# A change to a kernel

A Trainium2 kernel in raw Bass. Each change is traced through the code before it is run; then its result is given, and at the end why.

## The inputs

From the reference program:

~~~python
D_MODEL = 1024
BATCH = 1
SEQ = 256
DEPTH = 2
CHUNK = 64
Q_BLOCK = 128
NORM_EPS = 1e-6
D_RNN = D_MODEL
LRU_BLOCKS = 16
LRU_BLOCK_DIM = D_RNN // LRU_BLOCKS
CONV_WIDTH = 4
LRU_C = 8.0
DIFF_HEADS = 8
DIFF_HEAD_DIM = D_MODEL // DIFF_HEADS // 2
DIFF_WIDTH = DIFF_HEADS * 2 * DIFF_HEAD_DIM
SWA_Q_HEADS = 16
SWA_KV_HEADS = 2
SWA_HEAD_DIM = 64
SWA_GROUP = SWA_Q_HEADS // SWA_KV_HEADS
WINDOW = 128
WINDOW_CHUNKS = WINDOW // CHUNK
REL_BUCKETS = 32
REL_MAX_DISTANCE = 1024
N_ATTN_HEADS = DIFF_HEADS + SWA_Q_HEADS
N_BRANCHES = 3
PEER_HEADS = 8
PEER_N_KEYS = 128
PEER_N_EXPERTS = PEER_N_KEYS * PEER_N_KEYS
PEER_TOPK = 16
PEER_D_KEY = 256
PEER_HALF = PEER_D_KEY // 2
PEER_BLOCK = 128
SPLITS = (D_RNN, D_RNN, DIFF_WIDTH, DIFF_WIDTH, DIFF_WIDTH,
          SWA_Q_HEADS * SWA_HEAD_DIM, SWA_KV_HEADS * SWA_HEAD_DIM, SWA_KV_HEADS * SWA_HEAD_DIM)
D_IN_PROJ = sum(SPLITS)
kernel_name = "hybrid_lru_diffattn_swa_peer_block"
~~~

The reference program's inputs, by name, type and shape:

~~~text
x: float32 [1, 256, 1024]
rel_bias: float32 [32, 24]
final_norm_g: float32 [1024]
norm_mix_g: float32 [2, 1024]
w_in: float32 [2, 1024, 6400]
conv_w: float32 [2, 4, 1024]
conv_b: float32 [2, 1024]
lru_wx: float32 [2, 16, 64, 64]
lru_bx: float32 [2, 16, 64]
lru_wa: float32 [2, 16, 64, 64]
lru_ba: float32 [2, 16, 64]
lru_a_param: float32 [2, 1024]
diff_lambda: float32 [2, 4, 64]
diff_subln_g: float32 [2, 128]
swa_sinks: float32 [2, 16]
w_gate: float32 [2, 1024, 3072]
b_gate: float32 [2, 3072]
w_branch: float32 [2, 3, 1024, 1024]
w_out: float32 [2, 1024, 1024]
norm_ffn_g: float32 [2, 1024]
peer_wq: float32 [2, 1024, 2048]
peer_subkeys: float32 [2, 8, 2, 128, 128]
peer_u: float32 [2, 16384, 1024]
peer_v: float32 [2, 16384, 1024]
~~~

## The kernel

This version passes the check below. Parts that the changes do not touch are left out, as marked.

~~~python
import concourse.bass as bass
from concourse import mybir
from contextlib import ExitStack
import numpy as np
F32 = mybir.dt.float32
F32R = mybir.dt.float32r
U32 = mybir.dt.uint32
I32 = mybir.dt.int32
BF16 = mybir.dt.bfloat16
ALU = mybir.AluOpType
ACT = mybir.ActivationFunctionType
AX = mybir.AxisListType.X
P = 128
DEPTH = 2
SEQ = 256
D = 1024
DC = D // P
TT = SEQ // P
# ... lines 19 to 22 left out
N_OWN = 32
# ... lines 24 to 26 left out
KEYS = 128
# ... lines 28 to 35 left out
N_OUT = 8
N_WQ = 16
N_U = KEYS
N_V = KEYS
T_LRUX, T_LRUG, T_DQ, T_DK, T_DV, T_SQ, T_SK, T_SV = 0, 8, 16, 24, 32, 40, 48, 49
MIX_BLOCKS = N_IN + N_GATE + N_BRANCH + N_OUT
PEER_BLOCKS = N_WQ + N_U + N_V
LAYER_PAIRS = (MIX_BLOCKS + PEER_BLOCKS) // 2
V_MIXG, V_CONVW, V_CONVB, V_BX, V_BA, V_APAR, V_BGATE, V_FFNG, V_SUBLN, N_VEC = 0, 8, 40, 48, 56, 64, 72, 96, 104, 105
C_ID, C_IOTA, C_ROW, C_LANE, N_CST, C_SQUARE, C_REP, N_CST_ALL = 0, 128, 256, 257, 258, 258, 1282, 1410
N_FEAT = 8
N_DENSE = SEQ - N_OWN
# ... lines 48 to 70 left out
        self.sem, self.base = sem, 0
class Place:
    first = 0
class Chain:
    def __init__(self, eng, sem):
        self.eng, self.sem = eng, sem
        self.base, self.turn, self.per, self.n = 0, None, 0, 0
# ... lines 78 to 85 left out
        self.base, self.turn, self.per, self.n = self.base + self.n, turn, per, 0
    def leave(self, turns):
        assert self.n == self.per, (self.n, self.per)
        self.base, self.turn, self.n = self.base + turns * self.per, None, 0
def blocks_loop(eng, first, count, body):
    fours = count // 4
    if fours:
        with eng.Fori(0, fours) as n:
            for i in range(4):
                body(n * 4 + i, n * 4 + (first + i), (first + i) % 4, n, i)
    for b in range(4 * fours, count):
        body(b, first + b, (first + b) % 4, None, b - 4 * fours)
def trunk(nc, stream, u_rows, ffn_g, vecs, cst, rel_bias, bucket_onehot, lam_consts, final_g, diff_lambda, sinks,
          lru_w, subkeys, x_in, out):
    top = ExitStack()
    def sb(stack, name, shape, dt=F32):
        return stack.enter_context(nc.sbuf_tensor(name, shape, dt))
    with top:
        def sem(name):
            return top.enter_context(nc.semaphore(name))
        flags, place = [], Place()
        def flag(name, mix=0, peer=0):
            f = Flag(sem(name))
            flags.append((f, mix, peer))
            return f
        def begin(layer, peer):
            place.first = layer * 2 * LAYER_PAIRS + (MIX_BLOCKS if peer else 0)
            for f, in_mix, in_peer in flags:
                f.base = layer * (in_mix + in_peer) + (in_mix if peer else 0)
        x = sb(top, "x", [P, TT, D])
        consts = sb(top, "consts", [P, N_CST])
        vecs_sb = sb(top, "vecs_sb", [P, DEPTH, N_VEC])
        raw = sb(top, "raw", [P, 2, 2, D])
        w_hi = sb(top, "w_hi", [P, 4, 512], F32R)
# ... lines 120 to 127 stand in the diff
        warm = sb(top, "warm", [P, 1])
        halfpow = sb(top, "halfpow", [P, 16])
        zeros = sb(top, "zeros", [P, 512])
        bank = [top.enter_context(nc.psum_tensor(f"bank{i}", [P, 512], F32)) for i in range(8)]
        ident = consts[:, C_ID:C_ID + P]
        iota = consts[:, C_IOTA:C_IOTA + P]
# ... lines 134 to 138 left out
        w_hi_done, w_parts, w_used = sem("w_hi_done"), sem("w_parts"), sem("w_used")
        s_act, s_dve, s_top = sem("s_act"), sem("s_dve"), sem("s_top")
        x_in_done = [sem(f"x_in{i}") for i in range(TT)]
        const_in, vec_in, rel_in, rel_mm, line_done, line_out, hankel_out = [sem(n) for n in ("const_in", "vec_in", "rel_in", "rel_mm", "line_done", "line_out", "hankel_out")]
        gain_in, out_done, stored = sem("gain_in"), sem("out_done"), sem("stored")
        up_read = flag("up_read", N_IN + N_GATE + N_BRANCH, N_WQ + N_U)
        a_hi_done, a_parts = flag("a_hi_done", N_OUT, N_V), flag("a_parts", N_OUT, N_V)
# ... lines 146 to 152 stand in the diff
        lru_xg, lru_exp, lru_u = flag("lru_xg", DC), flag("lru_exp", DC), flag("lru_u", DC)
        lru_sqrt, lru_done, lru_out = flag("lru_sqrt", DC), flag("lru_done", 1), flag("lru_out", DC)
        vt_done, vt_read = flag("vt_done", 1), flag("vt_read", 1)
        vn_read = flag("vn_read", 4)
        sk_turned = flag("sk_turned", 4 * 16)
        hank_in = [flag(f"hank_in{i}", 8 * 16) for i in range(2)]
# ... lines 159 to 168 left out
        cand_done, cand_in, cand_top = flag("cand_done", 0, N_ROUNDS), flag("cand_in", 0, TT * PEER_HEADS + N_ROUNDS), flag("cand_top", 0, TT * PEER_HEADS)
        soft_in, soft_out, routed = flag("soft_in", 0, N_ROUNDS), flag("soft_out", 0, N_ROUNDS), flag("routed", 0, 1)
        zeros_set, cleared = sem("zeros_set"), flag("cleared", 16 * 16)
        mass_done, scattered = flag("mass_done", 0, N_ROUNDS - 1), flag("scattered", 0, 16 * P)
        spread_in = [flag(f"spread_in{i}", 0, 8 * 16) for i in range(2)]
        spread_done = flag("spread_done", 0, 16)
        rt_done, picks_in = flag("rt_done", 0, 2), flag("picks_in", 0, 1)
        feat_done, feat_out, feat_in = flag("feat_done", 0, 1), flag("feat_out", 0, 16), flag("feat_in", 0, 2 * 16)
# ... lines 177 to 182 stand in the diff
        row_used, own_gelu = flag("row_used", 0, 2 * OWN_PICKS), flag("own_gelu", 0, 1)
        def load_pairs(sp, first, end):
            def load(p, slot):
                g = p + place.first // 2
                for o in range(2):
                    sp.wait_ge(w_parts, g * 4 + (2 * o + 2))
# ... lines 189 to 191 left out
            odd = (first + place.first // 2) % 2
# ... lines 193 to 201 left out
        def used(blk):
            return (blk + place.first) * 2 + 6
        def split_hi_half(act, b, r, k):
            blk, ring = b + place.first, (r + place.first) % 4
# ... lines 206 to 208 left out
            act.wait_ge(w_used, blk * 2 + (k + 1))
            act.activation(w_hi[:, (ring % 2) * 2 + k, :], raw[:, slot, sub, 512 * k:512 * k + 512], ACT.Copy).then_inc(w_hi_done, 1)
# ... lines 211 to 213 left out
        def split_half(dve, b, r, k):
            blk, ring = b + place.first, (r + place.first) % 4
# ... lines 216 to 218 left out
            dve.tensor_tensor(w_lo[:, q, :], raw[:, slot, sub, 512 * k:512 * k + 512], w_hi[:, q, :].bitcast(F32), ALU.subtract).then_inc(w_parts, 1)
# ... lines 220 to 222 left out
        def up_half(pe, b, ring, k, ps, rhs_hi, rhs_lo, gated=False):
# ... lines 224 to 226 left out
            pe.wait_ge(w_parts, (b + place.first) * 2 + (k + 9))
            for c in range(4):
                if gated:
                    pe.wait_ge(h_done.sem, h_done.base + 4 * k + c + 1)
                hi, lo = w_hi[:, q, P * c:P * c + P], w_lo[:, q, P * c:P * c + P]
                first, last = k == 0 and c == 0, k == 1 and c == 3
                pe.matmul(ps, hi, rhs_hi(4 * k + c), start=first, stop=False)
                pe.matmul(ps, hi, rhs_lo(4 * k + c), start=False, stop=False)
                ins = pe.matmul(ps, lo, rhs_hi(4 * k + c), start=False, stop=last)
            ins.then_inc(w_used, 1)
        def up_block(pe, b, ring, ps, rhs_hi, rhs_lo, gated=False):
            for k in range(2):
                up_half(pe, b, ring, k, ps, rhs_hi, rhs_lo, gated)
        def down_part(pe, ring, acc, t, k, first, last, cols):
            a, q = ring % 2, (ring % 2) * 2 + k
            hi, lo = a_hi[:, a, cols[t]], a_lo[:, a, cols[t]]
            ps = acc[2 * t + k][:, :]
            pe.matmul(ps, hi, w_hi[:, q, :], start=first, stop=False)
            pe.matmul(ps, hi, w_lo[:, q, :], start=False, stop=False)
            return pe.matmul(ps, lo, w_hi[:, q, :], start=False, stop=last)
        def down_block(pe, b, ring, k_blk, acc, first, cols):
            blk = b + place.first
            pe.wait_ge(a_parts.sem, k_blk + (a_parts.base + 1))
            for k in range(2):
                pe.wait_ge(w_parts, blk * 2 + (k + 9))
# ... lines 252 to 257 stand in the diff
            pe.wait_ge(w_parts, blk * 2 + 10)
            for t in range(TT):
                for k in range(2):
                    down_part(pe, ring, acc, t, k, False, True, cols).then_inc(acc_done.sem, 1)
            pe.wait_ge(acc_done.sem, acc_done.base + 2 * TT)
            pe.sem_inc(w_used, 2)
        def table_of(act, ch, func):
            ch(act.activation(warm[:], halfpow[:, 0:1], func))
        def wait_x(eng, start, t, k):
            if start:
                eng.wait_ge(x_in_done[t], 16)
            else:
                eng.wait_ge(x_done.sem, x_done.base - 2 * TT + 2 * t + k + 1)
        MIX_COLS = (slice(0, P), slice(P, 2 * P))
        PEER_COLS = (slice(P, 2 * P), slice(0, P))
        def norm_squares(act, start, junk):
            for t in range(TT):
                for k in range(2):
                    wait_x(act, start, t, k)
                    act.activation(junk[:, 4 * t + 2 * k:4 * t + 2 * k + 2, :].rearrange("p a b -> p (a b)"), x[:, t, 512 * k:512 * k + 512], ACT.Square, scale=1.0 / 32, accum_out=ss[:, t, k:k + 1]).then_inc(sq_done.sem, 1)
        def norm_rstd(dve, t):
            dve.wait_ge(sq_done.sem, sq_done.base + 2 * t + 2)
            dve.scalar_tensor_tensor(out=ms[:, t:t + 1], in0=ss[:, t, 0:1], scalar=EPS, in1=ss[:, t, 1:2], op0=ALU.add, op1=ALU.add).then_inc(ms_done.sem, 1)
            dve.wait_ge(rstd_done.sem, rstd_done.base + t + 1)
        def norm_pool(pool):
            for t in range(TT):
                pool.wait_ge(ms_done.sem, ms_done.base + t + 1)
                pool.tensor_tensor(rstd[:, t:t + 1], ms[:, t:t + 1], halfpow[:, 0:1], ALU.pow).then_inc(rstd_done.sem, 1)
        def norm_diag(dve, diag):
            for t in range(TT):
                norm_rstd(dve, t)
                dve.tensor_scalar(diag[:, t, :], ident, rstd[:, t:t + 1], None, ALU.mult).then_inc(diag_done.sem, 1)
        def norm_hi(act, gain):
            for c in range(DC):
                act.wait_ge(tp_done.sem, tp_done.base + c + 1)
                act.activation(h_hi[:, c, :], bank[2 + c % 6][:, 0:SEQ], ACT.Copy, scale=gain[:, c:c + 1]).then_inc(h_hi_done.sem, 1)
        def norm_lo(dve, gain):
            for c in range(DC):
# ... lines 296 to 298 left out
        def norm_pe(pe, diag, place_of):
# ... lines 300 to 308 left out
            for c in range(6, DC):
# ... lines 310 to 312 left out
        def part_hi(act, src, k, a, n=SEQ):
            act.activation(a_hi[:, a, SEQ - n:SEQ], src(k), ACT.Copy).then_inc(a_hi_done.sem, 1)
        def part_lo(dve, src, k, a, n=SEQ):
            dve.wait_ge(a_hi_done.sem, a_hi_done.base + k + 1)
            dve.tensor_tensor(a_lo[:, a, SEQ - n:SEQ], src(k), a_hi[:, a, SEQ - n:SEQ].bitcast(F32), ALU.subtract).then_inc(a_parts.sem, 1)
        def add_to_x(dve, acc):
            for t in range(TT):
                for k in range(2):
                    part = x[:, t, 512 * k:512 * k + 512]
                    dve.wait_ge(acc_done.sem, acc_done.base + 2 * t + k + 1)
                    dve.tensor_tensor(part, part, acc[2 * t + k][:, :], ALU.add).then_inc(x_done.sem, 1)
        def one(ap):
            return ap.rearrange("p o s -> p (o s)")
        with ExitStack() as part:
# ... lines 327 to 330 left out
            def start_sync(sp):
                sp.sem_inc(w_parts, 8)
# ... lines 333 to 352 left out
            def start_tensor(pe):
                pe.sem_inc(w_used, 4)
                pe.sem_inc(up_read.sem, 2)
                pe.sem_inc(lru_mm.sem, 2)
                pe.sem_inc(lru_sig.sem, 2)
                pe.sem_inc(g_done.sem, 2)
                pe.sem_inc(hot_act.sem, 2)
                pe.wait_ge(rel_in, 32)
                pe.matmul(bank[7][0:N_BIAS, 0:N_REL], rel_sb[:], onehot_sb[:], start=True, stop=True).then_inc(rel_mm, 1)
        with ExitStack() as part:
# ... lines 363 to 399 left out
            HALVES = [2 * B_AT] + [2 * B_AT + 3 * m - (m > 0) for m in range(1, 16)] + [2 * B_BR + 16, 2 * B_BR + 18]
            def PAIRS_SPLIT(m):
                return HALVES[m + 1] // 4 + 2
            def read_at(m, late):
                last = range(HALVES[m], HALVES[m] + 2) if late else range(HALVES[m - 1] + 2, HALVES[m]) if m else ()
                return [H // 2 for H in last if H % 2]
            OUTS = (T_LRUG, T_DQ, T_SQ)
            def mix_sync(sp, layer):
# ... lines 408 to 423 left out
                sp.wait_ge(lru_u.sem, lru_u.base + DC)
# ... lines 425 to 475 left out
            def mix_scalar(act, ch, layer):
# ... lines 477 to 484 left out
                act.wait_ge(w_used, used(0))
                act.activation(proj[:, 0, :], bank[0][:, 0:SEQ], ACT.Copy).then_inc(up_read.sem, 1)
                def project(first, count, func, bias):
                    def body(k, blk, ring, n, i):
                        split_hi(act, blk + 1, (ring + 1) % 4)
                        act.wait_ge(w_used, used(blk))
# ... lines 491 to 501 left out
                def read_proj(blk, ring):
                    act.wait_ge(w_used, used(blk))
                    act.activation(one(proj[:, bass.ds(blk, 1), :]), bank[ring % 2][:, 0:SEQ], ACT.Copy).then_inc(up_read.sem, 1)
# ... lines 505 to 529 left out
                for i in range(8):
# ... lines 531 to 534 left out
                    elif i < 4:
                        act.wait_ge(w_used, used(T_DV + 7))
                        for k in range(2):
                            t = i // 2
                            act.activation(v_nat[:, t, 512 * k:512 * k + 512], bank[4 + 2 * t + k][:, :], ACT.Copy).then_inc(vn_read.sem, 1)
                    read_proj(blk, i % 4)
                for b in (48, 49):
# ... lines 542 to 545 left out
                    act.wait_ge(w_used, used(b))
                    act.activation(proj[:, b, :], bank[b % 2][:, 0:SEQ], ACT.Copy).then_inc(up_read.sem, 1)
# ... lines 548 to 550 left out
                def read_gate(b):
                    g = b - N_IN
                    act.wait_ge(w_used, used(b))
# ... lines 554 to 556 left out
                def exps(m, t):
# ... lines 558 to 560 left out
                    lo, hi = keys_of(swa, t)
# ... lines 562 to 566 left out
                def read_turned(m):
                    swa = m >= HEADS_DIFF
                    for t in range(TT):
# ... lines 570 to 572 left out
                        act.activation(prob_t[:, t, pick, :], T[:, pick, :], ACT.Copy).then_inc(pt_read.sem, 1)
                def read_values(m):
                    s, swa = m % 2, m >= HEADS_DIFF
                    for t in range(TT):
                        act.wait_ge(pv_done.sem, pv_done.base + 2 * m + t + 1)
                        if swa:
                            act.activation(proj[:, T_SQ - HEADS_DIFF + m, P * t:P * t + P], bank[6 + t][:, 0:P], ACT.Copy).then_inc(pv_read.sem, 1)
                        else:
                            act.activation(o_nat[:, t, m, :], bank[6 + t][:, 0:P], ACT.Copy, scale=rz[s][:, 2 * t:2 * t + 1]).then_inc(pv_read.sem, 1)
# ... lines 582 to 584 left out
                def swa_hi(c):
                    act.wait_ge(pv_read.sem, pv_read.base + 2 * (HEADS_DIFF + c + 4))
                    act.activation(o_hi[:, 16 + c:20 + c, :], proj[:, T_SQ + c:T_SQ + c + 4, :], ACT.Copy).then_inc(o_hi_done.sem, 1)
# ... lines 588 to 593 left out
                act.activation(v_swa[:], bank[6][:, 0:SEQ].rearrange("p (a b) -> p a b", a=TT), ACT.Copy).then_inc(vt_read.sem, 1)
                for m in range(16):
# ... lines 596 to 611 left out
                    if m in (1, 2, 3, 4):
                        c = 2 * (m - 1)
                        act.activation(o_hi[:, c:c + 2, :], proj[:, T_LRUG + c:T_LRUG + c + 2, :], ACT.Copy).then_inc(o_hi_done.sem, 1)
# ... lines 615 to 619 left out
                for k in range(8, 16):
# ... lines 621 to 623 left out
                    if k in (11, 12):
                        for i in (k - 11, k - 9):
                            t, h = i // 2, 4 * (i % 2)
                            act.wait_ge(ot_done.sem, ot_done.base + i + 1)
                            act.activation(proj[:, T_DQ + h:T_DQ + h + 4, P * t:P * t + P], bank[2 + i][:, :].rearrange("p (a b) -> p a b", a=4),
                                           ACT.Copy, scale=subln).then_inc(ot_read.sem, 1)
                    if k in (13, 14):
                        c = 4 * (k - 13)
                        act.wait_ge(ot_read.sem, ot_read.base + 4)
                        act.activation(o_hi[:, 8 + c:12 + c, :], proj[:, T_DQ + c:T_DQ + c + 4, :], ACT.Copy).then_inc(o_hi_done.sem, 1)
# ... lines 634 to 642 left out
            def mix_vector(dve, ch, layer):
# ... lines 644 to 714 left out
                with dve.Fori(0, 4) as n:
                    for k in range(2):
# ... lines 717 to 723 left out
                        dve.scalar_tensor_tensor(out=g, in0=a_sq[:, k, :], scalar=1.0, in1=g, op0=ALU.add, op1=ALU.mult).then_inc(lru_u.sem, 1)
# ... lines 725 to 739 left out
                dve.wait_ge(lru_out.sem, lru_out.base + DC)
                dve.sem_inc(lru_done.sem, 1)
                on, on_sq = [v.rearrange("p a b s -> p (a b) s") for v in (o_nat, o_sq)]
                ch(dve.tensor_scalar(subln, lam_c[:, 1:2], vec[:, V_SUBLN:V_SUBLN + 1], None, ALU.mult))
                def logits(m):
# ... lines 745 to 750 left out
                    for t in range(TT):
                        lo, hi = keys_of(swa, t)
                        f = 0 if t else P
                        for c in range(2):
                            at = 2 * t + c
                            dve.wait_ge(scored.sem, scored.base + 4 * m + 3 + c)
                            dve.tensor_tensor_reduce(out=prob(s, t)[:, c, lo:hi], in0=bank[2 + 2 * s + c][:, P * t + lo:P * t + hi],
                                                     in1=hank[:, s, c if swa else 0, lo + f:hi + f], scale=-SCALE,
                                                     scalar=nsink[:, 2 * (m - HEADS_DIFF) + c:2 * (m - HEADS_DIFF) + c + 1] if swa else 3e38,
                                                     op0=ALU.add, op1=ALU.min, accum_out=nmax[s][:, at:at + 1]).then_inc(ttr_done.sem, 1)
                def weigh_probs(m):
                    s, swa = m % 2, m >= HEADS_DIFF
                    for t in range(TT):
                        lo, hi = keys_of(swa, t)
# ... lines 765 to 767 left out
                        if swa:
                            dve.tensor_scalar(pt[:, 0, lo:hi], pt[:, 0, lo:hi], rz[s][:, 2 * t:2 * t + 1], None, ALU.mult)
                            dve.tensor_scalar(pt[:, 1, lo:hi], pt[:, 1, lo:hi], rz[s][:, 2 * t + 1:2 * t + 2], None, ALU.mult).then_inc(attn_done.sem, 1)
                        else:
                            ch(dve.scalar_tensor_tensor(out=ratio[s][:, t:t + 1], in0=rz[s][:, 2 * t + 1:2 * t + 2], scalar=nlam, in1=zsum[s][:, 2 * t:2 * t + 1],
                                                        op0=ALU.mult, op1=ALU.mult))
                            dve.scalar_tensor_tensor(out=pt[:, 0, lo:hi], in0=pt[:, 1, lo:hi], scalar=ratio[s][:, t:t + 1], in1=pt[:, 0, lo:hi],
                                                     op0=ALU.mult, op1=ALU.add).then_inc(attn_done.sem, 1)
                    if swa:
                        i = m - HEADS_DIFF
                        quarter = slice(4 * (i // 2), 4 * (i // 2) + 4)
                        if i % 2 == 0:
                            dve.wait_ge(pv_read.sem, pv_read.base + TT * HEADS_DIFF)
# ... lines 781 to 790 left out
                def gate_lru(b):
# ... lines 792 to 796 left out
                    dve.wait_ge(w_used, used(b))
# ... lines 798 to 804 left out
                for m in range(16):
# ... lines 806 to 817 left out
                    if m == 14:
                        dve.tensor_scalar(oss, oss, 1.0 / P, EPS, ALU.mult, ALU.add).then_inc(on_sum.sem, 1)
# ... lines 820 to 823 left out
                for k in range(8, 16):
# ... lines 825 to 832 left out
                    dve.wait_ge(w_used, used(blk))
                    ch(dve.tensor_tensor(gated[:, m % 2, :], gates[:, 16 + m, :], bank[ring % 2][:, 0:SEQ], ALU.mult))
                    dve.sem_inc(up_read.sem, 1)
# ... lines 836 to 841 left out
                with dve.Fori(0, 2) as n:
                    ch.enter(n, 8)
                    for i in range(4):
# ... lines 845 to 848 left out
                        dve.wait_ge(w_used, used(blk))
                        ch(dve.tensor_tensor(gated[:, i % 2, :], one(gates[:, bass.ds(m + 8 * BRANCHES[2], 1), :]), bank[ring % 2][:, 0:SEQ], ALU.mult))
                        dve.sem_inc(up_read.sem, 1)
                        acc = one(mix[:, bass.ds(m, 1), :])
                        ch(dve.tensor_tensor(acc, acc, gated[:, i % 2, :], ALU.add))
                ch.leave(2)
                dve.sem_inc(mix_done.sem, 1)
# ... lines 856 to 863 left out
            def mix_tensor(pe, layer):
# ... lines 865 to 880 left out
                def scores(m):
# ... lines 882 to 888 left out
                    for t in range(TT):
                        lo, hi = keys_of(swa, t)
                        for c in range(2):
                            r = slice(64 * c, 64 * c + 64)
                            pe.matmul(bank[2 + 2 * s + c][:, P * t + lo:P * t + hi], q[r, P * t:P * t + P], k[r, lo:hi], start=True, stop=True).then_inc(scored.sem, 1)
# ... lines 894 to 904 left out
                def values(m):
                    swa = m >= HEADS_DIFF
                    g = (m - HEADS_DIFF) // 4
                    for t in range(TT):
                        pe.wait_ge(pt_read.sem, pt_read.base + 2 * m + t + 1)
                        for c in range(2 if swa else 1):
                            for kt in range(t + 1):
                                first, last = kt == 0, kt == t
# ... lines 913 to 925 left out
                for c in range(DC):
                    blk = T_DV + c
                    for k in range(2):
                        q = (blk % 2) * 2 + k
                        pe.wait_ge(w_parts, (blk + place.first) * 2 + (k + 9))
                        for t in range(TT):
                            hi, lo, ps = h_hi[:, c, P * t:P * t + P], h_lo[:, c, P * t:P * t + P], bank[4 + 2 * t + k][:, :]
# ... lines 933 to 935 left out
                        ins.then_inc(w_used, 1)
                pe.sem_inc(up_read.sem, 8)
                blocks_loop(pe, T_SQ, B_AT - 2 - T_SQ, body)
                pe.wait_ge(lru_sig.sem, lru_sig.base + DC + 2)
# ... lines 940 to 943 left out
                for t in range(TT):
                    ins = pe.transpose(bank[6][:, P * t:P * t + P], proj[:, T_SV, P * t:P * t + P], ident)
# ... lines 946 to 955 left out
                for k in range(8, 16):
# ... lines 957 to 961 left out
                    if k == 10:
                        pe.wait_ge(on_done.sem, on_done.base + 2)
                        for i in range(4):
                            for j in range(4):
                                ins = pe.transpose(bank[2 + i][:, P * j:P * j + P], o_nat[:, i // 2, 4 * (i % 2) + j, :], ident)
                            ins.then_inc(ot_done.sem, 1)
                pe.wait_ge(o_parts.sem, o_parts.base + 12)
                blocks_loop(pe, B_BR + 16, 8, lambda k, blk, ring, n, i: up_block(pe, blk, ring, bank[ring % 2][:, 0:SEQ], *branch(1)))
                pe.wait_ge(ot_read.sem, ot_read.base + 4)
                down_block(pe, B_OUT, B_OUT % 4, 0, bank[2:6], True, MIX_COLS)
                blocks_loop(pe, B_OUT + 1, N_OUT - 2, lambda k, blk, ring, n, i: down_block(pe, blk, ring, k + 1, bank[2:6], False, MIX_COLS))
                down_last(pe, MIX_BLOCKS - 1, (MIX_BLOCKS - 1) % 4, N_OUT - 1, bank[2:6], MIX_COLS)
        with ExitStack() as part:
            A = sb(part, "A", [P, KEYS, N_DENSE])
            row = sb(part, "row", [P, RING, D])
            h_rep = sb(part, "h_rep", [P, D])
            picks = sb(part, "picks", [P, 3, P])
            picks_t = sb(part, "picks_t", [P, 2, P])
            feats = sb(part, "feats", [P, N_FEAT, P], BF16)
            turned = sb(part, "turned", [P, N_FEAT, P], BF16)
            square = sb(part, "square", [P, 4 * 256])
            square_of = square[:].bitcast(BF16).rearrange("p (i n) -> p i n", i=4)
            mass = sb(part, "mass", [P, PEER_HEADS, TOPK])
            cell_at = sb(part, "cell_at", [P, PEER_HEADS, TOPK], U32)
            hot = sb(part, "hot", [P, 2, 2, 4, P])
            best = sb(part, "best", [P, 2, 2, TOPK])
# ... lines 988 to 990 left out
            g_all, own = [hot[:].rearrange("p a b c d -> p (a b c d)")[:, D * i:D * i + D] for i in range(2)]
            turn_own = picks[:, 2, :]
# ... lines 993 to 995 left out
            own_at = turned[:, 0:2, :].rearrange("p a b -> p (a b)").bitcast(F32)
            first_of = picks[:, 1, 2 * OWN_PICKS:3 * OWN_PICKS].bitcast(I32)
            whole = feats[:, 0:2, :].rearrange("p a b -> p (a b)").bitcast(I32)
            lists = hot[:, 0, :, 0:2, :]
            again = hot[:, 1, 0, 0:2, :]
# ... lines 1001 to 1007 stand in the diff
            flat = whole_A[:, FREE * N_DENSE:end_A]
            UNITS = PEER_HEADS
            spot = [0]
            def scratch(n, k):
                a = spot[0]
# ... lines 1013 to 1018 left out
            B_U, B_V = N_WQ, N_WQ + N_U
            spread_tile = [h_hi[:, 4 * i:4 * i + 4, :].rearrange("p c s -> p (c s)").bitcast(F32).rearrange("p (k t) -> p k t", t=P) for i in range(2)]
            stream_rows = stream.rearrange("n b p c -> (n b p) c")
            def first_row_v(layer):
                return (layer * 2 * LAYER_PAIRS + MIX_BLOCKS + B_V) * P
            def peer_gpsimd(pool, layer):
# ... lines 1025 to 1032 left out
                for h in range(PEER_HEADS):
# ... lines 1034 to 1037 left out
                    for r in range(TOPK):
                        pool.indirect_dma_start(cells, bass.IndirectOffsetOnAxis(ap=cell_at[:, h, r:r + 1], axis=0), mass[:, h, r:r + 1], None,
                                                compute_op=ALU.add).then_inc(scattered.sem, 16)
                pool.wait_ge(scattered.sem, scattered.base + 16 * P)
                pool.wait_ge(up_read.sem, up_read.base + 2 + B_V)
# ... lines 1043 to 1060 left out
            def peer_sync(sp, layer):
# ... lines 1062 to 1065 left out
                def own_lanes():
                    sp.wait_ge(feat_done.sem, feat_done.base + 1)
                    for g in range(LANE_GROUPS):
                        for i, kept in enumerate((own_at, picks[:, 2, :])):
                            sp.dma_start(lane[N_OWN * g:N_OWN * g + N_OWN, i, :], kept[0:N_OWN, OWN_PICKS * g:OWN_PICKS * g + OWN_PICKS]).then_inc(lanes_in.sem, 16)
# ... lines 1071 to 1080 left out
            def end_sync(sp):
# ... lines 1082 to 1085 left out
                sp.wait_ge(stored, 16 * 2 * TT)
# ... lines 1087 to 1094 left out
            def peer_scalar(act, ch, layer):
# ... lines 1096 to 1099 left out
                act.wait_ge(w_used, used(0))
                act.activation(q_t[:, 0, :], bank[0][:, 0:SEQ], ACT.Copy).then_inc(up_read.sem, 1)
                def read_up(dst, func):
                    def body(k, blk, ring, n, i):
                        split_hi(act, blk + 1, (ring + 1) % 4)
                        act.wait_ge(w_used, used(blk))
# ... lines 1106 to 1108 left out
                for i in range(8):
                    act.wait_ge(sc_done.sem, sc_done.base + i + 1)
                    act.activation(score[:, 4 * i:4 * i + 4, :].rearrange("p a b -> p (a b)"), bank[2 + i % 6][:, :], ACT.Copy).then_inc(sc_read.sem, 1)
# ... lines 1112 to 1116 left out
                def stage_lists(r, u):
                    g = ROUND_UNIT[r] + u
                    act.activation(lists[:, u % 2, :, :], score[:, 2 * g:2 * g + 2, :], ACT.Copy).then_inc(lists_in.sem, 1)
# ... lines 1120 to 1123 left out
                def read_gelu(k, ring):
                    act.wait_ge(w_used, used(k + B_U))
                    act.activation(one(A[:, bass.ds(k, 1), :]), bank[ring % 2][:, 0:N_DENSE], ACT.Gelu_apprx_tanh).then_inc(up_read.sem, 1)
                def plain(first, count):
                    blocks_loop(act, B_U + first, count, lambda k, blk, ring, n, i: (split_hi(act, blk + 1, (ring + 1) % 4), read_gelu(k + first, ring)))
                for r in range(N_ROUNDS):
# ... lines 1130 to 1135 left out
                    for k in range(at + 2, pick):
# ... lines 1137 to 1144 left out
                        if k == pick - 1:
                            act.wait_ge(cand_done.sem, cand_done.base + r + 1)
                            act.activation(lists[:, 0, 0, 0:N_CAND], cand[:, 0, :], ACT.Copy).then_inc(cand_in.sem, 1)
                        read_gelu(k, ring)
                    with act.Fori(0, heads - 1) as n:
                        for i in range(4):
                            k, ring = n * 4 + (pick + i), (B_U + pick + i) % 4
                            split_hi(act, k + (B_U + 1), (ring + 1) % 4)
                            if i == 3:
                                act.wait_ge(cand_top.sem, cand_top.base + n + (ROUND_UNIT[r] + 1))
                                act.activation(one(sel_s[:, bass.ds(n, 1), :]), best[:, 0, 0, :], ACT.Copy)
                                act.activation(lists[:, 0, 0, 0:N_CAND], one(cand[:, bass.ds(n + 1, 1), :]), ACT.Copy).then_inc(cand_in.sem, 1)
# ... lines 1157 to 1160 left out
                    act.activation(sel_s[:, heads - 1, :], best[:, 0, 0, :], ACT.Copy).then_inc(cand_in.sem, 1)
# ... lines 1162 to 1181 left out
                def weighted_hot(g, s):
                    act.wait_ge(dist_done.sem, dist_done.base + g + 1)
                    act.wait_ge(g_done.sem, g_done.base + g + 1)
                    for k in range(4):
                        ins = act.activation(hot[:, s, 1, k, :], bank[6 + s][:, P * k:P * k + P], ACT.Relu, scale=-2.0, bias=picks_t[:, 1, bass.ds(g * 4 + (N_OWN + k), 1)])
# ... lines 1187 to 1198 left out
                part_hi(act, src, 0, 0, N_DENSE)
                def ahead(k, blk, ring, n, i):
                    split_hi(act, blk + 1, (ring + 1) % 4)
                    part_hi(act, src, k + 1, (ring + 1) % 2, N_DENSE)
                def eights(first, end):
                    with act.Fori(0, end - first) as n:
                        for i in range(8):
                            if i == 7:
                                act.wait_ge(spread_done.sem, n + (spread_done.base + first + 2))
                            ahead(n * 8 + (8 * first + i), n * 8 + (B_V + 8 * first + i), i % 4, n, i)
                eights(0, 8)
                act.wait_ge(row_used.sem, row_used.base + OWN_PICKS)
                act.activation(dots, dots, ACT.Gelu_apprx_tanh).then_inc(own_gelu.sem, 1)
                eights(8, 15)
# ... lines 1213 to 1225 stand in the diff
                ahead = lambda k, blk, ring, n, i: split_lo(dve, blk + 1, (ring + 1) % 4)
                blocks_loop(dve, 1, N_WQ - 1, ahead)
                def best_lists(r, behind_first):
                    dve.sem_clear(s_top)
                    for u in range(ROUND_HEADS[r]):
# ... lines 1231 to 1259 left out
                def candidates(r):
# ... lines 1261 to 1264 left out
                    for i in range(PAIR_RANKS + 1):
# ... lines 1266 to 1273 left out
                        dve.tensor_tensor(cand[:, 0:heads, o:o + m], s1, s2, ALU.add)
                        ins = dve.scalar_tensor_tensor(out=cand_i[:, 0:heads, o:o + m], in0=i1, scalar=float(KEYS), in1=i2, op0=ALU.mult, op1=ALU.add)
# ... lines 1276 to 1335 left out
                def lane_rows():
# ... lines 1337 to 1344 left out
                    dve.scalar_tensor_tensor(out=lane_at[:, 1, :], in0=key, scalar=float(1 - KEYS * KEYS), in1=code, op0=ALU.mult, op1=ALU.add).then_inc(lanes_done.sem, 1)
# ... lines 1346 to 1375 left out
                ch(dve.tensor_scalar(feats[:, 0, :], picks[:, 1, :], -float(KEYS // 2), None, ALU.add))
# ... lines 1377 to 1385 left out
                def plain_hot(g, s):
                    dve.tensor_tensor(hot[:, s, 0, :, :], spread(iota.rearrange("p (o k) -> p o k", o=1), 1, 4),
                                      spread(picks_t[:, 0, bass.ds(g * 4 + N_OWN, 4)].rearrange("p (k o) -> p k o", o=1), 2, KEYS), ALU.is_equal).then_inc(hot_done.sem, 1)
# ... lines 1389 to 1392 left out
                for b in range(B_U + FREE + 1, B_V + 1):
                    split_lo(dve, b, b % 4)
                    if b == B_V - 5:
                        dve.wait_ge(picks_in.sem, picks_in.base + 1)
                        plain_hot(0, 0)
                    if b == B_V - 4:
                        plain_hot(1, 1)
                    if b == B_V - 2:
                        lane_rows()
                dve.wait_ge(up_read.sem, up_read.base + 2 + B_V)
# ... lines 1403 to 1410 left out
                def spread_product(i):
                    there, part_a = spread_in[i % 2], A[:, 8 * i:8 * i + 8, N_DENSE - P:N_DENSE]
# ... lines 1413 to 1420 left out
                def row_add(j):
# ... lines 1422 to 1425 left out
                    dve.scalar_tensor_tensor(out=own, in0=row[:, n % RING, :], scalar=dots[:, j:j + 1], in1=own, op0=ALU.mult, op1=ALU.add).then_inc(row_used.sem, 1)
                spread_product(0)
                part_lo(dve, src, 0, 0, N_DENSE)
                dve.memset(own, 0.0)
                ch(dve.tensor_scalar(turn_own, iota, consts[:, C_LANE:C_LANE + 1], None, ALU.is_equal))
                for k in range(N_V - 1):
                    if k % 8 == 3 and k < 120:
                        spread_product((k + 5) // 8)
                    split_lo(dve, B_V + k + 1, (k + 1) % 4)
                    part_lo(dve, src, k + 1, (k + 1) % 2, N_DENSE)
# ... lines 1436 to 1441 stand in the diff
                        if k == block_of(OWN_PICKS + j):
# ... lines 1443 to 1449 stand in the diff
                body = lambda k, blk, ring, n, i: up_block(pe, blk, ring, bank[ring % 2][:, 0:SEQ], *h_rhs)
                dense = (lambda c: h_hi[:, c, N_OWN:SEQ], lambda c: h_lo[:, c, N_OWN:SEQ])
                up_dense = lambda k, blk, ring, n, i: up_block(pe, blk, ring, bank[ring % 2][:, 0:N_DENSE], *dense)
                up_block(pe, 0, 0, bank[0][:, 0:SEQ], *h_rhs, gated=True)
                blocks_loop(pe, 1, N_WQ - 1, body)
                pe.wait_ge(up_read.sem, up_read.base + 2 + N_WQ)
# ... lines 1456 to 1465 left out
                for k in range(2):
                    ins = pe.matmul(bank[4 + k][:, :], turn_own, x[:, 1, 512 * k:512 * k + 512], start=True, stop=True)
                ins.then_inc(rep_mm.sem, 1)
                blocks_loop(pe, B_U, FREE, up_dense)
                pe.wait_ge(routed.sem, routed.base + 1)
                pe.wait_ge(rep_done.sem, rep_done.base + 1)
                for i in range(2):
                    pe.transpose(bank[4 + i][:, 0:P], picks[:, 2 * i, :], ident).then_inc(rt_done.sem, 1)
                blocks_loop(pe, B_U + FREE, N_U - FREE - 4, up_dense)
                def squares(g, turn, i):
                    pe.wait_ge(hot_act.sem, hot_act.base + g + 1)
                    pe.matmul(bank[6 + i % 2][:, :], one(turned[:, bass.ds(turn + N_OWN // 16, 1), :]), square_of[:, i, :], start=True, stop=True).then_inc(dist_done.sem, 1)
# ... lines 1478 to 1486 left out
                blocks_loop(pe, B_U + N_U - 4, 3, up_dense)
                weights(0, 0)
                weights(1, 1)
                blocks_loop(pe, B_U + N_U - 1, 1, up_dense)
                squares(2, 0, 2)
                squares(3, 0, 3)
                with pe.Fori(0, N_GROUPS // 4 - 1) as n:
                    for i in range(4):
                        weights(n * 4 + (i + 2), i % 2)
# ... lines 1496 to 1507 stand in the diff
                start_sync(sp)
                for layer in range(DEPTH):
                    begin(layer, False)
                    mix_sync(sp, layer)
                    begin(layer, True)
# ... lines 1513 to 1527 left out
            def _(act):
# ... lines 1529 to 1536 left out
                norm_squares(act, False, junk)
# ... lines 1538 to 1562 left out
def constants():
# ... lines 1564 to 1570 left out
    top = bf16_bits((j * j).astype(np.float32))
# ... lines 1572 to 1620 left out
~~~

## The check

Each version is built for the chip and then run in the instruction-level simulator with its race detector on. The run must end, and the outputs must be finite and agree with the reference within bounds. A version can fail by a data race, a semaphore race, a deadlock, NaN or inf, wrong values, a read of memory that it has not written, or a refusal by the build. The simulator fills memory that was never written with NaN and refuses most reads of bytes that still belong to an earlier tile.

## Change 1, to the kernel above

~~~diff
--- before.py
+++ after.py
@@ -120,8 +120,8 @@
         w_lo = sb(top, "w_lo", [P, 4, 512], F32R)
         h_hi = sb(top, "h_hi", [P, DC, SEQ], F32R)
         h_lo = sb(top, "h_lo", [P, DC, SEQ], F32R)
-        a_hi = sb(top, "a_hi", [P, 2, SEQ], F32R)
-        a_lo = sb(top, "a_lo", [P, 2, SEQ], F32R)
+        a_two = sb(top, "a_two", [P, 2, 2, SEQ], F32R)
+        a_hi, a_lo = a_two[:, :, 0, :], a_two[:, :, 1, :]
         ss = sb(top, "ss", [P, TT, 2])
         ms = sb(top, "ms", [P, TT])
         rstd = sb(top, "rstd", [P, TT])
@@ -146,7 +146,7 @@
         sq_done, ms_done, rstd_done = flag("sq_done", 2 * TT, 2 * TT), flag("ms_done", TT, TT), flag("rstd_done", TT, TT)
         diag_done, tp_done = flag("diag_done", TT, TT), flag("tp_done", DC, DC)
         h_hi_done, h_done = flag("h_hi_done", DC, DC), flag("h_done", DC, DC)
-        acc_done, x_done = flag("acc_done", 2 * TT, 2 * TT), flag("x_done", 2 * TT, 2 * TT)
+        acc_done, x_done = flag("acc_done", 2 * TT, 0), flag("x_done", 2 * TT, 2 * TT)
         small_in = flag("small_in", 4 * 16)
         lam_sum, lam_exp, lam_done = flag("lam_sum", 1), flag("lam_exp", 1), flag("lam_done", 1)
         conv_done, lru_mm, lru_sig = flag("conv_done", DC), flag("lru_mm", DC), flag("lru_sig", DC)
@@ -177,6 +177,7 @@
         dist_done, hot_act, hot_done = flag("dist_done", 0, N_GROUPS), flag("hot_act", 0, N_GROUPS), flag("hot_done", 0, N_GROUPS)
         g_done, g_read = flag("g_done", 0, N_GROUPS), flag("g_read", 0, N_GROUPS)
         own_in = flag("own_in", 0, 16)
+        v_acc, y_half, y_done, y_turned = flag("v_acc", 0, DC), flag("y_half", 0, DC), flag("y_done", 0, DC), flag("y_turned", 0, 2 * TT)
         gain_row_in, rep_scaled, rep_mm, rep_done = flag("gain_row_in", 0, 16), flag("rep_scaled", 0, 1), flag("rep_mm", 0, 1), flag("rep_done", 0, 1)
         lanes_in, lanes_done = flag("lanes_in", 0, 2 * LANE_GROUPS * 16), flag("lanes_done", 0, 1)
         row_in = [flag(f"row_in{i}", 0, 2 * OWN_PICKS // RING * 16) for i in range(RING)]
@@ -252,6 +253,24 @@
                 for t in range(TT):
                     ins = down_part(pe, ring, acc, t, k, first, False, cols)
                 ins.then_inc(w_used, 1)
+        def up_values(pe, b, ring, k_blk, first, last=False):
+            blk, a = b + place.first, ring % 2
+            pe.wait_ge(a_parts.sem, k_blk + (a_parts.base + 1))
+            for k in range(2):
+                q = a * 2 + k
+                pe.wait_ge(w_parts, blk * 2 + (k + 9))
+                for c in range(4):
+                    acc = bank[4 * k + c]
+                    both = acc[:, 0:2 * N_DENSE].rearrange("p (i n) -> p i n", i=2)
+                    hi, lo = w_hi[:, q, P * c:P * c + P], w_lo[:, q, P * c:P * c + P]
+                    if last:
+                        pe.matmul(acc[:, 0:N_DENSE], lo, a_two[:, a, 0, N_OWN:SEQ], start=False, stop=False)
+                        pe.matmul(both, hi, a_two[:, a, :, N_OWN:SEQ], start=False, stop=True).then_inc(v_acc.sem, 1)
+                    else:
+                        pe.matmul(both, hi, a_two[:, a, :, N_OWN:SEQ], start=first, stop=False)
+                        ins = pe.matmul(acc[:, 0:N_DENSE], lo, a_two[:, a, 0, N_OWN:SEQ], start=False, stop=False)
+                if not last:
+                    ins.then_inc(w_used, 1)
         def down_last(pe, b, ring, k_blk, acc, cols):
             blk = b + place.first
             pe.wait_ge(a_parts.sem, k_blk + (a_parts.base + 1))
@@ -1001,7 +1020,8 @@
             FREE = 114
             whole_A = A[:].rearrange("p a b -> p (a b)")
             end_A = KEYS * N_DENSE
-            junk = whole_A[:, 0:8 * SEQ].rearrange("p (a b) -> p a b", b=SEQ)
+            y = whole_A[:, 0:8 * SEQ].rearrange("p (a b) -> p a b", b=SEQ)
+            junk = whole_A[:, 8 * SEQ:16 * SEQ].rearrange("p (a b) -> p a b", b=SEQ)
             keys_t = whole_A[:, end_A - 80 * P:end_A - 64 * P].rearrange("p (a k) -> p a k", k=KEYS)
             score = whole_A[:, end_A - 64 * P:end_A - 32 * P].rearrange("p (a k) -> p a k", k=KEYS)
             q_t = whole_A[:, end_A - 32 * P:end_A].rearrange("p (a s) -> p a s", s=SEQ)
@@ -1213,13 +1233,14 @@
                 blocks_loop(act, B_V + 120, 7, lambda k, blk, ring, n, i: ahead(k + 120, blk, ring, n, i))
                 if layer + 1 < DEPTH:
                     split_hi(act, PEER_BLOCKS, PEER_BLOCKS % 4)
+                for c in range(DC):
+                    act.wait_ge(v_acc.sem, v_acc.base + c + 1)
+                    act.activation(y[:, c, N_OWN:SEQ], bank[c][:, 0:N_DENSE], ACT.Copy).then_inc(y_half.sem, 1)
             def peer_vector(dve, ch, layer):
                 vec = vecs_sb[:, layer, :]
                 norm_diag(dve, diag_peer)
                 dve.wait_ge(own_in.sem, own_in.base + 16)
                 dve.tensor_scalar(turn_own, square[:, 0:P], rstd[:, 1:2], None, ALU.mult).then_inc(rep_scaled.sem, 1)
-                dve.memset(a_hi[:, :, 0:N_OWN].bitcast(F32), 0.0)
-                dve.memset(a_lo[:, :, 0:N_OWN].bitcast(F32), 0.0)
                 split_half(dve, 1, 1, 0)
                 norm_lo(dve, vec[:, V_FFNG:V_FFNG + DC])
                 split_half(dve, 1, 1, 1)
@@ -1436,6 +1457,8 @@
                     if k == block_of(OWN_PICKS):
                         dve.wait_ge(own_gelu.sem, own_gelu.base + 1)
                         ch(dve.tensor_tensor(dots, dots, lane[:, 1, :], ALU.mult))
+                    if k == 100:
+                        dve.memset(y[:, :, 0:N_OWN], 0.0)
                     for j in range(OWN_PICKS):
                         if k == block_of(j):
                             row_dot(j)
@@ -1443,7 +1466,14 @@
                             row_add(j)
                 if layer + 1 < DEPTH:
                     split_lo(dve, PEER_BLOCKS, PEER_BLOCKS % 4)
-                add_to_x(dve, bank[4:8])
+                for c in range(DC):
+                    dve.wait_ge(y_half.sem, y_half.base + c + 1)
+                    dve.tensor_tensor(y[:, c, N_OWN:SEQ], y[:, c, N_OWN:SEQ], bank[c][:, N_DENSE:2 * N_DENSE], ALU.add).then_inc(y_done.sem, 1)
+                for t in range(TT):
+                    for k in range(2):
+                        part = x[:, t, 512 * k:512 * k + 512]
+                        dve.wait_ge(y_turned.sem, y_turned.base + 2 * k + t + 1)
+                        dve.tensor_tensor(part, part, bank[2 * k + t][:, :], ALU.add).then_inc(x_done.sem, 1)
             def peer_tensor(pe, layer):
                 norm_pe(pe, diag_peer, (1, 0))
                 h_rhs = (lambda c: h_hi[:, c, :], lambda c: h_lo[:, c, :])
@@ -1496,12 +1526,20 @@
                         squares(n * 4 + (i + 4), n + 1, i)
                 weights(N_GROUPS - 2, 0)
                 weights(N_GROUPS - 1, 1)
-                down_block(pe, B_V, 0, 0, bank[4:8], True, PEER_COLS)
-                blocks_loop(pe, B_V + 1, N_V - 2, lambda k, blk, ring, n, i: down_block(pe, blk, ring, k + 1, bank[4:8], False, PEER_COLS))
+                up_values(pe, B_V, 0, 0, True)
+                blocks_loop(pe, B_V + 1, N_V - 2, lambda k, blk, ring, n, i: up_values(pe, blk, ring, k + 1, False))
+                up_values(pe, PEER_BLOCKS - 1, (PEER_BLOCKS - 1) % 4, N_V - 1, False, True)
                 pe.wait_ge(row_used.sem, row_used.base + 2 * OWN_PICKS)
                 for k in range(2):
-                    pe.matmul(bank[6 + k][:, :], turn_own, own[:, 512 * k:512 * k + 512], start=False, stop=False)
-                down_last(pe, PEER_BLOCKS - 1, (PEER_BLOCKS - 1) % 4, N_V - 1, bank[4:8], PEER_COLS)
+                    pe.wait_ge(y_done.sem, y_done.base + 2 * k + 2)
+                    pe.matmul(bank[2 * k + 1][:, :], turn_own, own[:, 512 * k:512 * k + 512], start=True, stop=False)
+                for k in range(2):
+                    pe.wait_ge(y_done.sem, y_done.base + 4 * k + 4)
+                    for t in range(TT):
+                        for c in range(4):
+                            ins = pe.matmul(bank[2 * k + t][:, P * c:P * c + P], y[:, 4 * k + c, PEER_COLS[t]], ident, start=t == 0, stop=t == 0 or c == 3)
+                        ins.then_inc(y_turned.sem, 1)
+                pe.sem_inc(w_used, 2)
         with nc.Block() as block:
             @block.sync
             def _(sp):
~~~

### Trace

1. Hunks in order.
 - `a_two` [P,2,2,SEQ] replaces `a_hi` and `a_lo`, which become views of it.
 - `acc_done` has peer count 0.
 - New flags: `v_acc`, `y_half`, `y_done` (8 each) and `y_turned` (4).
 - `up_values` writes all eight banks, columns 0:448.
 - `y` takes elements 0:2048 of `whole_A`; `junk` moves to 2048:4096.
 - Scalar gets eight bank reads into `y`.
 - Two memsets of the a columns 0:32 are gone; a memset of `y[:, :, 0:N_OWN]` at k==100 is new.
 - The vector engine gets eight adds into `y` and four adds into `x`.
 - The tensor engine gets `up_values`, the own matmul, sixteen turning matmuls and `sem_inc(w_used, 2)`.

2. Views. The bytes are the same: 2·2·256 fp32 against two times 2·256. `part_hi` writes `a_hi[:, a, 32:256]`, which is `a_two[:, a, 0, 32:256]`; `part_lo` writes row 1. The moving operand `a_two[:, a, :, N_OWN:SEQ]` is [P,2,224] and `both` is [P,2,224]. That makes 448 fp32 = 1792 bytes, inside a 2 KiB bank. Mix columns still use n=SEQ, so `MIX_COLS` reads written bytes. Nothing printed in the peer V phase now reads columns 0:32 of a, so the removed memsets leave no reader behind.

3. Arithmetic of `up_values`. The stationary operand is 128 experts × 128 model columns, and the moving one is experts × 224 tokens, so bank 4k+c holds model columns 512k+128c by token. Columns 0:224 collect hi·hi plus lo·hi; columns 224:448 collect hi·lo. For block 0, `start=first` is on the 448-wide matmul, and the lo matmul follows with start=False, so its bits are set and it adds. The PSUM page says that one `first_mm` clears the whole bank; here there is one group per bank. Block 60 adds on both. Block 127 runs the lo matmul first and then `both` with the increment, so `v_acc` c+1 marks bank c complete.

4. Are banks 0 to 3 free at block 0? The first matmul waits `a_parts.base + 1`, which needs `part_hi(0)` and `part_lo(0)`. Those come after every gelu read of banks 0/1 on scalar, and after `weighted_hot`, which reads banks 6/7. The reader of the weights' banks is in lines left out. `src(0)` needs A finished for all token groups, and the printed loops end the weights before V. That reader is not seen, and no fault is seen either.

5. Ring release. The scalar's `ahead` for k writes slot (k+1)%2 of a after `split_hi(blk+1)`, whose second half waits `w_used >= (blk+1)*2+2`. With 4 preset, that is 2·blk halves, so all of block blk−1 is read. `up_values` puts one increment on the last matmul of each half, so the reads of a and w by that half are finished. For k=0, slot 1 was last used long before. For k=126, block 125 is complete. The last block defers its two increments. `split_hi(PEER_BLOCKS)` needs only halves through block 270, so nothing waits on the deferred pair before the evacuation, and there is no cycle.

6. Deferred `pe.sem_inc(w_used, 2)`. Can it fire before the last block's w is read? The PSUM page says that a sequencer increment only follows dispatch. However, the preceding `pe.wait_ge(y_done.sem, y_done.base + 4 * k + 4)` with k=1 needs 8. That needs `y_half` 8 and `v_acc` 8, and those are completion increments on the last matmuls. The w ring is safe. The turning matmuls may still be running, but they read `y` and `ident`, not w.

7. Region of `y`. It covers A rows 0 to 9 (2048/224 = 9.14). The memset at k==100 follows `part_lo` of blocks 0 to 9 on the vector queue, and those waited `a_hi_done` for the scalar reads. `spread_product(0)` and `(1)` are earlier too. The scalar writes columns 32:256 only after `v_acc`, which requires all 128 a parts. The memset columns and the scalar columns are disjoint. The tensor engine sees the memset through `y_done`, which is later on the vector queue. All 256 columns are therefore written before they are read.

8. Evacuation. Scalar reads bank c, then increments `y_half`; the vector engine waits c+1 and then reads bank c's upper columns. Scalar is then on another bank, so the two never share one. The add has one PSUM input. The own matmul for k=0 writes bank 1 after `y_done` 2; for k=1 it writes bank 3 after 4. Turning for k=0 writes banks 0 and 1 after 4; for k=1 it writes banks 2 and 3 after 8. Each target has been evacuated.

9. Turning values. `y[:, 4k+c, PEER_COLS[t]]` transposed times `ident` gives tokens by 128 columns. For t=0 the columns are 128:256, each start=True on disjoint columns; clearing bits keeps the data of earlier quarters, and none of them is added to later. For t=1 the own matmul sets all 512 columns, then start=False adds. Own tokens sit in lanes 0:32 of t=1, where `y` is zero. `row_used` 2·OWN_PICKS gates `own`. Stop falls on c==3 only; the PSUM page says that `last_mm` has no effect.

10. `x` adds. `y_turned` counts (k0,t0)=1, (k0,t1)=2, (k1,t0)=3, (k1,t1)=4. The vector engine waits 2k+t+1: 1, 3, 2, 4. Its order is t then k, which `wait_x` expects. The banks `2*k+t` match.

11. Bases. Mix of layer 0 leaves `acc_done` at 4; peer adds none; the layer 1 mix base is 4. That is consistent, since `down_last` and `add_to_x` are printed in peer nowhere now. The new flags move by 8, 8, 8 and 4 per layer, as incremented.

12. `junk`. Final squares may start at `x_done` 1 while the tensor engine still reads `y`; the move to 2048:4096 makes them disjoint. In the peer start, region 2048:4096 lies below `keys_t` at 18432. `diag_peer` is defined in lines left out.

13. Next layer. The norm matmuls reuse banks 2 to 7 only after the diagonal, which the vector engine writes after all four `x` adds, so bank 3 is not overwritten early. DMA loads of the next mix into bytes that alias `y` or `own` are gated in lines left out; the earlier `w_used` pair came after the `acc_done` wait, while the new one can precede the last reads of `y`. No printed line shows a load that uses it so.

14. Weighing. No printed line gives a fault. The riskiest new access is the turning read of `y` with the overwriting of banks 0 to 3, closed by `pe.wait_ge(y_done.sem, y_done.base + 4 * k + 4)`. The remaining doubt is unseen aliasing across the layer boundary, a possible race. The forecast is a pass.

Verdict before the run: it passes the check (chance of passing: 77 in 100).

### Result

The version passed the check. It also gave the right result on a Trainium2 chip.

## Why change 1 passed

A near version failed with a data race:

~~~text
RaceCondition: Single-core race (core 0)
WRITE(A) without proper synchronization with prior op READ(A) which is PE instruction #16598, but this WRITE is only synchronized with PE instructions through #16597.
Prior Instruction I-23285 :  PE Matmult out=[dt.float32@bank1_set:[[512, 128], [1, 128]]] in=[dt.float32@consts_set:[[258, 128], [1, 128]], dt.float32@A_set:[[28672, 128], [1, 128]]] start_tensor_calc=False stop_tensor_calc=False tile_size=(128, 128) tile_position=(0, 0) 
[cut]
~~~

From that version to this one:

~~~diff
--- before.py
+++ after.py
@@ -1022,5 +1022,5 @@
             end_A = KEYS * N_DENSE
             y = whole_A[:, 0:8 * SEQ].rearrange("p (a b) -> p a b", b=SEQ)
-            junk = whole_A[:, 0:8 * SEQ].rearrange("p (a b) -> p a b", b=SEQ)
+            junk = whole_A[:, 8 * SEQ:16 * SEQ].rearrange("p (a b) -> p a b", b=SEQ)
             keys_t = whole_A[:, end_A - 80 * P:end_A - 64 * P].rearrange("p (a k) -> p a k", k=KEYS)
             score = whole_A[:, end_A - 64 * P:end_A - 32 * P].rearrange("p (a k) -> p a k", k=KEYS)
~~~

The weakest place is the hand-over from the turning matmuls to the closing squares. `x_done` first rises after `y_turned` reaches 1, when only bank 0's four turning matmuls are finished; twelve may still have to read `y`. The first square of the final `norm_squares(act, False, junk)` waits only for that first `x_done`, then writes `junk`. In this version `junk` is elements 2048:4096 of `whole_A` and `y` is 0:2048, so nothing collides.

The near version put both on `0:8 * SEQ`. Its message names a WRITE of A ordered with PE only through #16597, and a prior read by a matmul out to bank1 with `start_tensor_calc=False`. That matches the first t=1 turning matmul, directly after bank 0's incrementing one. The writer is cut from the message, but only the line of `junk` differs between the versions, so it is a write to `junk`; of those, the printed final squares are the ones that follow the turning matmuls.

The deciding rule is from the message and the code: a write must be ordered after every earlier read of its bytes, and a count of one quarter orders only that quarter. Before the change, `junk` stood at the same place, but PE read its V operands from `a_hi`, `a_lo` and the w buffers, and x was updated after `acc_done`, so no PE read of that region was open then. The near version was not run on a chip.

The trace in hindsight. The forecast was right. Step 12 decided it: squares may start at `x_done` 1 while `y` is read, and the move makes them disjoint.

Step 9 is false in "Stop falls on c==3 only": `stop=t==0 or c==3` also sets stop on all four t=0 matmuls of each k, so ten of the sixteen carry it. The race does not depend on this.

Steps 4, 12 and 13 left the weights' readers, `diag_peer` and next-layer loads to lines left out; step 7 also relies on the unprinted `src`. The simulator pass settles that no race there was found in that run.

To carry over. When a change turns a scratch region into an operand that the tensor engine reads late, check every other view of those bytes, and check whether its first writer waits for the last read or only for the first partial count.
